# Prompt and sample tokens through mLSTM, paged attention, MLPs and norms

A Trainium2 kernel in raw Bass, and a series of changes to it. Each change is traced through the code, then its result is given.

The kernel carries 256 prompt and 64 sample tokens, stored feature-major in X, through an mLSTM layer, attention over own and paged keys, two MLPs and four layer norms. Weights pass through four raw buffers; the Scalar engine rounds each tile into WH, the Vector engine puts the remainder into WL, and the Tensor engine adds three products per chunk into a PSUM bank. The tiles are counted in s_hi, s_lo, s_mm and the two s_ev semaphores, which order slot and bank reuse. In each norm GpSimd accumulates the sums, the Tensor engine adds them over partitions, the Vector engine forms mu and var, the Scalar engine supplies a first inverse square root and the Vector engine refines it by one Newton step. Only semaphores order the engines; `Own` makes an engine wait for the completion of its own last instruction.

## The inputs

The reference program's inputs, by name, type and shape:

~~~text
x_prompt: float32 [1, 256, 1024]
x_sample: float32 [8, 8, 1024]
state_C: float32 [1, 8, 8, 64, 128]
state_n: float32 [1, 8, 8, 64]
state_m: float32 [1, 8, 8]
cache_k: float32 [80, 128, 8, 128]
cache_v: float32 [80, 128, 8, 128]
page_table: int32 [8, 8]
w_in_a: float32 [1, 1024, 3088]
b_gate_a: float32 [1, 16]
w_out_a: float32 [1, 1024, 1024]
w_q_b: float32 [1, 1024, 1024]
w_out_b: float32 [1, 1024, 1024]
w_kv: float32 [1024, 2048]
w_up: float32 [2, 1024, 4096]
w_down: float32 [2, 4096, 1024]
ln_g: float32 [2, 2, 1024]
ln_b: float32 [2, 2, 1024]
~~~

## The kernel

This version passes the check below. Parts that the changes do not touch are left out, as marked.

~~~python
import numpy as np
import concourse.bass as bass
from concourse import mybir
from contextlib import ExitStack
F32 = mybir.dt.float32
F32R = mybir.dt.float32r
I32 = mybir.dt.int32
ALU = mybir.AluOpType
ACT = mybir.ActivationFunctionType
AX = mybir.AxisListType
DM = 1024
NC8 = DM // 128
TP, TS = 256, 64
T = TP + TS
RING = 12
NB, LS = 8, 8
H = 8
DK = 64
PAGES = 8
PG = 128
NPG = NB * PAGES
BIG = 1.0e30
ALPHA = 4.0 ** 0.25
EPS = 1e-5
QSCALE = 128.0 ** -0.5
Q_QK, Q_V, Q_O, Q_WOA, Q_MLP0, Q_WK, Q_WV, Q_WQ, Q_WOB, Q_MLP1, N_QUADS = 0, 1, 2, 3, 4, 12, 13, 14, 15, 16, 24
SIDE_BY_SIDE = (Q_MLP0, Q_WK, Q_MLP1)
UPS = [Q_MLP0 + 2 * g for g in range(4)] + [Q_MLP1 + 2 * g for g in range(4)]
ACT_QUADS = sorted([Q_QK, Q_V, Q_O, Q_WK, Q_WV, Q_WQ] + UPS)
NT = 8 * N_QUADS
RAW, SPL = 4, 4
SLOPES = [2.0 ** -(h + 1) for h in range(H)]
def constants():
# ... lines 34 to 56 left out
    key = np.tile(np.arange(PAGES * PG) - PAGES * PG, (128, 1)).astype(np.float32)
# ... lines 58 to 64 left out
    n = np.tile(np.arange(4) + 1.0, (128, 2)).astype(np.float32)
# ... lines 66 to 72 left out
def bcast(ap, axis, n):
    v = ap.unsqueeze(axis)
    shape = list(v.shape)
    shape[axis] = n
    return v.to_broadcast(shape)
class Own:
    def __init__(self, eng, sem):
        self.eng, self.sem, self.n, self.shift = eng, sem, 0, 0
    def __call__(self, ins):
        self.n += 1
        ins.then_inc(self.sem, 1)
        self.eng.wait_ge(self.sem, self.shift + self.n)
def evac(t):
    q = t // 8
    mine = q in ACT_QUADS
    before = sum(1 for x in range(q) if (x in ACT_QUADS) == mine)
    return (0 if mine else 1), 8 * before + t % 8 + 1
def build(nc, x_prompt, x_sample, state_C, state_n, state_m, cache_k, cache_v, page_table,
# ... lines 91 to 94 left out
    with ctx:
        at = [nc.sbuf_base + (-nc.sbuf_base) % 64]
        top = nc.sbuf_usable_end
        def put(name, shape, dt=F32, where=at):
            size = 4 * int(np.prod(shape[1:]))
            t = nc.alloc_sbuf_tensor_at(name, shape, dt, offset=where[0])
            where[0] += size + (-size) % 32
            assert where[0] <= top, (name, where[0], top)
            return t
        raw2_at = at[0] + 2 * 8192
        raw = [put(f"raw{i}", [128, 8, 256]) for i in range(RAW)]
        WH = [put(f"w_hi{i}", [128, 8, 128], F32R) for i in range(SPL)]
        WL = [put(f"w_lo{i}", [128, 8, 128], F32R) for i in range(SPL)]
        X = put("x", [128, NC8, T])
        xh_at = at[0]
        XH = put("x_hi", [128, NC8, T], F32R)
        XL = put("x_lo", [128, NC8, T], F32R)
        qk_at = [at[0]]
        hh_at = at[0]
        HH = put("h_hi", [128, NC8, T], F32R)
        HL = put("h_lo", [128, NC8, T], F32R)
        QA = put("q_attn", [128, H, T], F32, qk_at)
        KA = put("k_attn", [128, H, T], F32, qk_at)
        VT = put("v_tok", [128, 3, DM])
        FR = [put(f"fm{i}", [128, T]) for i in range(2)]
        fs_at = at[0]
        FS = [put(f"sq{i}", [128, T]) for i in range(2)]
        A1 = put("sum_x", [128, T])
        A2 = put("sum_xx", [128, T])
        SQ = put("xx", [128, T])
        base = put("base", [128, 268])
        ident, ones, bmask = base[:, 0:128], base[:, 128:256], base[:, 256:264]
        bmask4 = base[:, 264:268]
        lnT = put("ln_cols", [128, 64])
        bg = put("b_gate", [40, 1])
        table = put("page_table", [1, NB * PAGES], I32)
        phase_const = [at[0]]
        cat = put("attn_tables", [128, 384 + 1024 + 256 + 2 + 8])
        dist, keys, bias_own = cat[:, 0:384], cat[:, 384:1408], cat[:, 1408:1664]
        slope, nidx = cat[:, 1664:1666], cat[:, 1666:1674]
        cml = put("mlstm_tables", [128, 448 + 2 * T], F32, phase_const)
        n0 = put("n0", [8, H * DK], F32, phase_const)
        assert phase_const[0] <= at[0]
        phase = at[0]
        a = [phase]
        C0 = put("C", [128, 4, NB, 128], F32, a)
        ewk = [a[0]]
        E = [put(f"decay{i}", [128, 448], F32, a) for i in range(2)]
        W = [put(f"weight{i}", [128, 448], F32, a) for i in range(2)]
        wsK = put("wsk", [128, 3, 512], F32, a)
        wgraw = put("wg_raw", [128, 8, 16], F32, ewk)
        WGH = put("wg_hi", [128, 8, 128], F32R, ewk)
        WGL = put("wg_lo", [128, 8, 128], F32R, ewk)
        lnN = put("ln_rows", [64, 128], F32, ewk)
        assert ewk[0] <= a[0]
        wk2 = [a[0] - 6144 - 7168]
# ... lines 151 to 159 left out
        CQ = put("state_times_q", [128, 4, 128], F32, cq_at)
# ... lines 161 to 166 left out
        R = [put(f"row{i}", [8, T], F32, a) for i in range(6)]
# ... lines 168 to 176 left out
        KT = [put(f"k_turned{i}", [128, H, 256], F32, b_) for i in range(2)]
        pt_at = [phase]
        PT = [put(f"probs_turned{i}", [128, 16, 128], F32, pt_at) for i in range(2)]
# ... lines 180 to 189 left out
        L = [put(f"logits{i}", [128, 2, PAGES * PG], F32, b_) for i in range(2)]
        PL = [put(f"p_logit{i}", [128, 384], F32, pr) for i in range(2)]
        PTt = [put(f"p_turned{i}", [128, 384], F32, pr) for i in range(2)]
        pst = put("p_stats", [128, 8 * 8], F32, pr)
        ON = []
# ... lines 195 to 198 left out
        YO = [put(f"y_out{i}", [128, 3, 256], F32, yo_at) for i in range(4)]
        KO = [put(f"turned{i}", [128, 3, 128], F32, ko_at) for i in range(2)]
# ... lines 201 to 203 left out
        QZ = [put("q_padded0", [128, H, 4, 32], F32, b_), put("q_padded1", [128, H, 4, 32], F32, free_at)]
        PTo.insert(0, put("own_turned0", [64, 2, 128], F32, b_))
        PO = put("own_probs", [128, 2, 2, 64], F32, b_)
        sm = put("soft_small", [128, 2, 56], F32, b_)
        AT = put("attn_prompt", [128, H, TP], F32, b_)
        AO = put("attn_sample", [128, H, TS], F32, b_)
        ps = [ctx.enter_context(nc.psum_tensor(f"ps{i}", [128, 512], F32)) for i in range(8)]
        def sem(name):
            return ctx.enter_context(nc.semaphore(name))
# ... lines 213 to 257 left out
        SCORE_BANK = (4, 7, 5, 6)
        TURN_BANK = (2, 3, 0, 2)
        def dense_bank(t):
            if t % 8 == 4 and t // 8 in (Q_MLP0, Q_MLP1):
                return ps[5]
            return ps[9 - t % 8] if t % 8 in (2, 3) and t // 8 in SIDE_BY_SIDE else ps[t % 2]
        def c_bank(j, half):
            return ps[6 - 2 * (j % 2) + half]
        def soft(G):
            return sm[:, G, 0:8], sm[:, G, 8:10], sm[:, G, 10:20]
        def page_banks(P):
            return (2, 3) if P >= 6 and P % 2 else (0, 1)
        block = ctx.enter_context(nc.Block())
        def lhs_k(w):
            return w.rearrange("(k p) n -> p k n", p=128)
        win = w_in_a[0]
        def wsrc(u):
            q, j = u // 4, u % 4
            c = 256 * j
            w, c0 = {Q_QK: (win, 0), Q_V: (win, 1024), Q_O: (win, 2048), Q_WOA: (w_out_a[0], 0),
                     Q_WK: (w_kv, 0), Q_WV: (w_kv, 1024), Q_WQ: (w_q_b[0], 0), Q_WOB: (w_out_b[0], 0)}[q]
            return lhs_k(w[:, c0 + c:c0 + c + 256])
        def y_copy(m, odd, eng, copy, done):
            n = 2 * m + odd
            eng.wait_ge(s_yt, n + 1)
            c = slice(128 * odd, 128 * odd + 128)
            copy(YO[m][:, 0:2, c], ps[4 + n % 4][:, 0:256].rearrange("p (t c) -> p t c", t=2))
            copy(YO[m][0:64, 2, c], ps[4 + n % 4][0:64, 256:384]).then_inc(done, 1)
        @block.sync
        def _(sp):
            def load_unit(u, src, more=0):
                if isinstance(more, int) and u < RAW:
                    pass
                else:
                    sp.wait_ge(s_lo, 2 * (u - RAW) + 2 + 2 * more)
                sp.dma_start(raw[u % RAW][:, :, :], src).then_inc(s_raw[u % RAW], 16)
            sp.dma_start(base[:, :], c_base).then_inc(s_base, 16)
            sp.dma_start(VT[:, 0:2, :], x_prompt[0].rearrange("(t p) c -> p t c", p=128)).then_inc(s_x, 16)
# ... lines 296 to 305 left out
            load_unit(3, wsrc(3))
            sp.dma_start(lnN[0:32, :], ln_g.rearrange("l w (c p) -> (l w c) p", p=128)).then_inc(s_ln, 16)
            sp.dma_start(lnN[32:64, :], ln_b.rearrange("l w (c p) -> (l w c) p", p=128)).then_inc(s_ln, 16)
            sp.dma_start(n0[:, :], state_n[0].rearrange("b h k -> b (h k)")).then_inc(s_n0, 16)
            sp.dma_start(table[:, :], page_table.rearrange("b p -> (b p)").unsqueeze(0)).then_inc(s_tab, 16)
# ... lines 311 to 316 left out
            def mlp_loads(first, m):
                with sp.Fori(0, 4) as g:
                    for j in range(4):
                        load_unit(4 * first + j, lhs_k(w_up[m][:, bass.ds(g * 1024 + 256 * j, 256)]), 8 * g)
                    for j in range(4):
                        load_unit(4 * first + 4 + j,
                                  lhs_k(w_down[m][bass.ds(g * 1024, 1024), 256 * j:256 * j + 256]), 8 * g)
# ... lines 324 to 365 left out
            for m in range(4):
                sp.wait_ge(s_yA, m + 1)
                sp.wait_ge(s_yD, m + 1)
                sp.dma_start(y_prompt[0, :, 256 * m:256 * m + 256].rearrange("(t p) d -> p t d", p=128),
                             YO[m][:, 0:2, :]).then_inc(s_yp, 16)
            sp.wait_ge(s_yp, 16 * 4)
        @block.tensor
        def _(pe):
            mm = nc.tensor.matmul
            def dense(t, hi, lo, chunk_ready=None, turn=0, ev_shift=0):
                if t >= 2 and dense_bank(t) in (ps[0], ps[1]):
                    e, n = evac(t - 2)
                    pe.wait_ge(s_ev[e], n + ev_shift)
                pe.wait_ge(s_lo, t + 1 + 16 * turn)
                out = dense_bank(t)[:, 0:T]
                for k in range(8):
                    if chunk_ready is not None:
                        pe.wait_ge(*chunk_ready(k))
                    mm(out, WH[t % SPL][:, k, :], hi[:, k, :], start=(k == 0), stop=False)
                    mm(out, WH[t % SPL][:, k, :], lo[:, k, :], start=False, stop=False)
                    last = mm(out, WL[t % SPL][:, k, :], hi[:, k, :], start=False, stop=(k == 7))
                last.then_inc(s_mm, 1)
            def dense3(t0, hi, lo, chunks, turn=0, ev_shift=0):
                for i in range(2):
                    e, n = evac(t0 + i - 2)
                    pe.wait_ge(s_ev[e], n + ev_shift)
                for k in range(8):
                    pe.wait_ge(s_xl, chunks + k + 1)
                    for i in range(3):
                        t = t0 + i
                        if k == 0:
                            pe.wait_ge(s_lo, t + 1 + 16 * turn)
                        out = dense_bank(t)[:, 0:T]
                        mm(out, WH[t % SPL][:, k, :], hi[:, k, :], start=(k == 0), stop=False)
                        mm(out, WH[t % SPL][:, k, :], lo[:, k, :], start=False, stop=False)
                        last = mm(out, WL[t % SPL][:, k, :], hi[:, k, :], start=False, stop=(k == 7))
                        if k == 7:
                            last.then_inc(s_mm, 1)
            def turn3(bank, src):
                nc.tensor.transpose(bank[:, 0:128], src[:, 0:128], ident)
                nc.tensor.transpose(bank[:, 128:256], src[:, 128:256], ident)
                return nc.tensor.transpose(bank[0:64, 256:384], src[:, 256:320], ident)
            pe.wait_ge(s_base, 16)
            pe.wait_ge(s_x, 32)
            for n in range(8):
                if n >= 2:
                    pe.wait_ge(s_xf, n - 1)
                c = slice(128 * n, 128 * n + 128)
                bank = ps[2 + n % 2]
                nc.tensor.transpose(bank[:, 0:128], VT[:, 0, c], ident)
                nc.tensor.transpose(bank[:, 128:256], VT[:, 1, c], ident)
                nc.tensor.transpose(bank[:, 256:320], VT[0:64, 2, c], ident[0:64, 0:64]).then_inc(s_xt, 1)
            pe.wait_ge(s_gl, 1)
            for k in range(8):
                pe.wait_ge(s_xl, k + 1)
                mm(ps[5][:, 0:T], WGH[:, k, :], XH[:, k, :], start=(k == 0), stop=False)
                mm(ps[5][:, 0:T], WGH[:, k, :], XL[:, k, :], start=False, stop=False)
                last = mm(ps[5][:, 0:T], WGL[:, k, :], XH[:, k, :], start=False, stop=(k == 7))
            last.then_inc(s_gp, 1)
            for n in range(8):
                dense(8 * Q_QK + n, XH, XL)
            pe.wait_ge(s_n0, 16)
            for j in range(4):
                last = nc.tensor.transpose(ps[7][:, 352 + 8 * j:360 + 8 * j], n0[:, 128 * j:128 * j + 128],
                                           ident[0:8, 0:8])
            pe.wait_ge(s_ln, 32)
            nc.tensor.transpose(ps[4][:, 0:64], lnN[:, :], ident[0:64, 0:64]).then_inc(s_lnt, 1)
            pe.wait_ge(s_ws, 1)
            for i in range(3):
                w = 128 if i < 2 else 64
                nc.tensor.transpose(ps[7][0:w, 8 * i:8 * i + 8], R[4][:, 128 * i:128 * i + w], ident[0:8, 0:8])
                nc.tensor.transpose(ps[7][0:w, 24 + 8 * i:32 + 8 * i], R[5][:, 128 * i:128 * i + w], ident[0:8, 0:8])
            pe.wait_ge(s_aex, 2)
            nc.tensor.transpose(ps[7][0:8, 48:56], ael, ident[0:8, 0:8])
            for j in range(4):
                s = sel[:, (8 + j) * 128:(9 + j) * 128]
# ... lines 442 to 456 left out
            for n in range(8):
# ... lines 458 to 460 left out
                if n >= 1:
                    pe.wait_ge(*((s_ev[0]), evac(8 * Q_V + n - 1)[1]))
                    if n == 1:
                        pe.wait_ge(s_lnc, 1)
                    if n >= 3:
                        pe.wait_ge(s_vc, n - 2)
                    turn3(ps[4 + (n - 1) % 2], FR[(n - 1) % 2]).then_inc(s_vt, 1)
            pe.wait_ge(s_ev[0], evac(8 * Q_V + 7)[1])
            pe.wait_ge(s_vc, 6)
            turn3(ps[4 + 7 % 2], FR[7 % 2]).then_inc(s_vt, 1)
            pe.wait_ge(s_ml, 32)
            pe.wait_ge(s_col, 1)
            for h in range(H):
                j, r = h // 2, slice(64 * (h % 2), 64 * (h % 2) + 64)
                hs = sel[:, 128 * h:128 * h + 128]
                S, MB, EM, DEN, NUM = ps[2], ps[3], ps[4], ps[5], ps[6 + h % 2]
# ... lines 477 to 493 left out
                c = slice(128 * h, 128 * h + 128)
                def weighted(dst, v0, v1, v2):
                    mm(dst[:, 0:256], v0, w[:, 0:256], start=True, stop=True)
                    mm(dst[:, 128:256], v1, w[:, 256:384], start=False, stop=True, skip_group_check=True)
                    mm(dst[:, 256:320], v2, w[:, 384:448], start=False, stop=True, skip_group_check=True)
# ... lines 499 to 508 left out
            def state_step(n):
                if n < 2:
                    pe.wait_ge(s_W, H)
                    for i in (2 * n, 2 * n + 1):
                        if i >= 2:
                            pe.wait_ge(s_wk, 2 * i - 2)
                        turn3(ps[2 + i % 2], kT[:, i, :]).then_inc(s_kt, 1)
                if n == 2:
                    pe.wait_ge(s_wk, 8)
# ... lines 518 to 523 left out
                    for q in range(2):
                        mm(ps[4][0:1, :], ones[:, 0:1], wsK[:, q, :], start=(q == 0), stop=(q == 1))
                    mm(ps[5][0:8, :], bmask[0:64, :], wsK[0:64, 2, :], start=True, stop=True).then_inc(s_np, 1)
                if 3 <= n < 7:
                    j = n - 3
# ... lines 529 to 545 left out
            def ln_stats(l):
                if l == 0:
                    pe.wait_ge(s_nadd, 2)
                q = (Q_WOA, Q_WK - 1, Q_WOB, N_QUADS - 1)[l]
                pe.wait_ge(s_st, l + 1)
                mm(ps[2][:, 0:T], ones, A1[:, :], start=True, stop=False)
                mm(ps[3][:, 0:T], ones, A2[:, :], start=True, stop=False)
                pe.wait_ge(s_ev[1], evac(8 * q + 7)[1])
                mm(ps[2][:, 0:T], ones, X[:, 7, :], start=False, stop=True).then_inc(s_lnp, 1)
                pe.wait_ge(s_sq7, l + 1)
                mm(ps[3][:, 0:T], ones, FS[0][:, :], start=False, stop=True).then_inc(s_lnp, 1)
            def mlp(q0, xl0, hl0):
                up0, dn0 = 8 * q0, 8 * q0 + 8
                def down(g):
                    for n in range(8):
                        dense(dn0 + n, HH, HL, (lambda k: (s_hl, hl0 + k + 1 + 8 * g)) if n == 0 else None, g, 8 * g)
                dense3(up0, XH, XL, xl0)
                for n in range(3, 8):
                    dense(up0 + n, XH, XL)
                down(0)
                with pe.Fori(1, 4) as g:
                    for n in range(8):
                        dense(up0 + n, XH, XL, None, g, 8 * g)
                    down(g)
# ... lines 570 to 572 left out
            def kv_turn(i):
# ... lines 574 to 580 left out
                if i >= 2:
                    pe.wait_ge(*((s_tc, i - 1) if i < 10 else (s_tv, i - 9)))
                turn3(ps[4 + i % 2], src).then_inc(s_tp, 1)
            dense3(8 * Q_WK, XH, XL, 16)
            kv_turn(0)
# ... lines 586 to 592 left out
            def p_scores(h):
                if h >= 1:
                    pe.wait_ge(s_pmx, h)
                pe.wait_ge(s_ev[0], evac(8 * Q_WQ + h)[1])
                mm(ps[2][:, 0:128], QA[:, h, 0:128], KA[:, h, 0:128], start=True, stop=True)
                mm(ps[2][:, 128:384], QA[:, h, 128:256], KA[:, h, 0:256], start=True, stop=True).then_inc(s_pS, 1)
            def p_turn(h):
# ... lines 600 to 604 left out
                nc.tensor.transpose(ps[3][:, 128:256], pl[:, 128:256], ident)
                nc.tensor.transpose(ps[3][:, 256:384], pl[:, 256:384], ident).then_inc(s_pT, 1)
            def p_out(h):
                pe.wait_ge(s_pTc, h + 1)
# ... lines 609 to 684 left out
            def o_bank(G, bb):
                return ps[4 + 2 * G + bb // 2]
# ... lines 687 to 730 left out
            for G in range(2):
                probs_turn(G)
                own_values(G)
                for bb in range(4):
                    page_values(G, bb)
                    if G == 1 and bb == 0:
                        out_turn(0)
            out_turn(1)
            for n in range(8):
                dense(8 * Q_WOB + n, XH, XL, (lambda k: (s_xl, 24 + k + 1)) if n == 0 else None)
            ln_stats(2)
            mlp(Q_MLP1, 32, 40)
            ln_stats(3)
            for n in range(8):
                pe.wait_ge(s_t, 15 + n // 2 + 1)
                if n % 2:
                    pe.wait_ge(s_F, n // 2 + 1)
                if n >= 4:
                    pe.wait_ge((s_yA, s_yD)[n % 2], n // 2 - 1)
                turn3(ps[4 + n % 4], X[:, n, :]).then_inc(s_yt, 1)
        @block.scalar
        def _(act):
            A = nc.scalar.activation
            own = Own(act, s_a)
            def split(t, turn=0):
                u = t // 2
                if t % 2 == 0:
                    act.wait_ge(s_raw[u % RAW], 16 * (u // RAW + 1) + 32 * turn)
                if t >= SPL:
                    act.wait_ge(s_mm, t - SPL + 1 + 16 * turn)
                A(WH[t % SPL][:, :, :], raw[u % RAW][:, :, 128 * (t % 2):128 * (t % 2) + 128], ACT.Copy)\
                    .then_inc(s_hi, 1)
            def tile(t, turn=0):
                act.wait_ge(s_mm, t + 1 + 16 * turn)
                return dense_bank(t)[:, 0:T]
            act.wait_ge(s_gw, 16)
            act.wait_ge(s_gz, 1)
            A(WGH[:, :, 0:8], wgraw[:, :, 0:8], ACT.Copy)
            A(WGH[:, :, 32:40], wgraw[:, :, 8:16], ACT.Copy).then_inc(s_gh, 1)
            for n in range(8):
                act.wait_ge(s_xf, n + 1)
                A(XH[:, n, :], X[:, n, :], ACT.Copy).then_inc(s_xh, 1)
                if n in (3, 5):
                    split((n - 3) // 2)
            split(2)
            split(3)
            def rows_log():
                act.wait_ge(s_gabs, 1)
                own(A(R[2][:, :], R[2][:, :], ACT.Exp, scale=-1.0))
                A(R[2][:, :], R[2][:, :], ACT.Ln, bias=1.0).then_inc(s_gln, 1)
            def rows_exp():
                act.wait_ge(s_mt, 1)
                A(R[1][:, :], R[1][:, :], ACT.Exp, scale=-1.0).then_inc(s_emn, 1)
                act.wait_ge(s_wsl, 1)
                A(R[5][:, :], R[5][:, :], ACT.Exp).then_inc(s_ws, 1)
                act.wait_ge(s_al, 2)
                A(atr[:, :], atr[:, :], ACT.Exp).then_inc(s_aex, 1)
                A(ael, ael, ACT.Exp).then_inc(s_aex, 1)
            for n in range(8):
                t = 8 * Q_QK + n
# ... lines 791 to 796 left out
                else:
                    A(kT[:, n - 4, :], tile(t), ACT.Copy, scale=DK ** -0.5).then_inc(s_ev[0], 1)
                split(t + 4)
            for n in range(8):
# ... lines 801 to 811 left out
            def h_rounded(h):
                act.wait_ge(s_hg, h + 1)
                A(HH[:, h, :], hg[:, :], ACT.Copy).then_inc(s_hh, 1)
            def abs_den(h):
                act.wait_ge(s_den, h + 1)
                if h >= 2:
                    act.wait_ge(s_hg, h - 1)
                A((A1, A2)[h % 2][:, :], ps[5][:, 0:T], ACT.Abs).then_inc(s_abs, 1)
            for h in range(H):
# ... lines 821 to 826 left out
                A(e[:, 256:384], e[:, 256:384], ACT.Exp, bias=cols[:, 8 + h:9 + h], scale=-1.0)
                A(e[0:64, 384:448], e[0:64, 384:448], ACT.Exp, bias=cols[0:64, 16 + h:17 + h], scale=-1.0)\
                    .then_inc(s_E, 1)
                o = tile(t)
                if h >= 2:
                    act.wait_ge(s_pd, h - 1)
                A(eo[h % 2][:, :], o, ACT.Exp, scale=-1.0).then_inc(s_ev[0], 1)
                act.wait_ge(s_emp, h + 1)
                if h >= 1:
                    act.wait_ge(s_pd, h)
                A(emS[:, :], ps[4][:, 0:T], ACT.Copy).then_inc(s_emc, 1)
                if h >= 1:
                    h_rounded(h - 1)
                split(t + 4)
            abs_den(H - 1)
            h_rounded(H - 1)
            outs = [0]
            def store(dst, src):
                act.dma_start(dst, src, allow_slow_non_contiguous=True).then_inc(s_out, 16)
                outs[0] += 1
            for n in range(8):
                t = 8 * Q_WOA + n
                split(t + 4)
                if n == 2:
                    act.wait_ge(s_np, 1)
                    A(npr[:, :], ps[4][0:1, :], ACT.Copy)
                    A(Wst[:, :], ps[3][:, :], ACT.Copy).then_inc(s_nadd, 1)
                    act.wait_ge(s_nadd, 2)
                    for h2 in range(2):
                        act.dma_start(p_C[0, 0].rearrange("(j t) k v -> t k j v", t=2)[h2],
                                      Wst[64 * h2:64 * h2 + 64, :].rearrange("p (j v) -> p j v", j=4)).then_inc(s_po, 16)
                    act.dma_start(p_n[0, 0].rearrange("h k -> (h k)").unsqueeze(0), npr[:, :]).then_inc(s_po, 16)
                    act.dma_start(s_n[0].rearrange("b h k -> b (h k)"), nout[:, :]).then_inc(s_po, 16)
                if n == 1:
                    act.wait_ge(s_nm, 1)
                    store(p_m[0, 0:1, :].rearrange("a h -> h a"), mnew[:, 0:1])
                    store(s_m[0].rearrange("b h -> h b"), mnew[:, 1:9])
            def ln(l, last=False):
                q = (Q_WOA, Q_WK - 1, Q_WOB, N_QUADS - 1)[l]
                act.wait_ge(s_ev[1], evac(8 * q + 7)[1])
                A(FS[0][:, :], X[:, 7, :], ACT.Square).then_inc(s_sq7, 1)
                act.wait_ge(s_var, l + 1)
                own(A(rs[:, :], var[:, :], ACT.Ln))
                A(rs[:, :], rs[:, :], ACT.Exp, scale=-0.5).then_inc(s_rs, 1)
                if not last:
                    for n in range(2):
                        act.wait_ge(s_t, 5 * l + n + 1)
                        A(XH[:, n, :], X[:, n, :], ACT.Copy).then_inc(s_xh, 1)
                for m in range(0 if last else 1, 4):
                    n = 2 * m + 1
                    act.wait_ge(s_t, 5 * l + m + 2 - last)
                    ins = A(X[:, n, :], X[:, n, :], ACT.Identity, bias=lnT[:, 32 + 8 * l + n:33 + 8 * l + n],
                            scale=lnT[:, 8 * l + n:8 * l + n + 1])
                    if last:
                        ins.then_inc(s_F, 1)
                    else:
                        own(ins)
                        A(XH[:, n - 1:n + 1, :], X[:, n - 1:n + 1, :], ACT.Copy).then_inc(s_xh, 2)
            def mlp(q0):
                with act.Fori(0, 4) as g:
                    mlp_round(8 * q0, q0, g, 8)
            def mlp_last(q0):
                with act.Fori(0, 3) as g:
                    mlp_round(8 * q0, q0, g, 8)
                mlp_round(8 * q0, q0, 3, 4)
# ... lines 892 to 914 left out
            def kv_out(i):
                act.wait_ge(s_tp, i + 1)
                if i >= 2:
                    act.wait_ge(s_to[i % 2], 32 * (i // 2))
                A(KO[i % 2][:, 0:2, :], ps[4 + i % 2][:, 0:256].rearrange("p (t c) -> p t c", t=2), ACT.Copy)
                A(KO[i % 2][0:64, 2, :], ps[4 + i % 2][0:64, 256:384], ACT.Copy).then_inc(s_tc, 1)
                act.wait_ge(s_tc, i + 1)
                act.dma_start(p_k[0, :, i, :].rearrange("(t p) d -> p t d", p=128), KO[i % 2][:, 0:2, :])\
                    .then_inc(s_to[i % 2], 16)
                act.dma_start(s_k_rows[:, i, :], KO[i % 2][0:64, 2, :]).then_inc(s_to[i % 2], 16)
            s_k_rows = s_k_d.rearrange("b t h d -> (b t) h d")
            for n in range(8):
# ... lines 927 to 931 left out
            for n in range(8):
                t = 8 * Q_WV + n
                o = tile(t)
                if n >= 2:
                    act.wait_ge(s_tp, 8 + n - 1)
                A(FR[n % 2][:, :], o, ACT.Copy).then_inc(s_ev[0], 1)
                split(t + 4)
                if n == 0:
                    kv_out(7)
            def p_exp(h):
                act.wait_ge(s_pmx, h + 1)
                pl, st = PL[h % 2], pst[:, 8 * h:8 * h + 8]
                A(pl[:, 0:128], pl[:, 0:128], ACT.Exp, bias=st[:, 0:1], accum_out=st[:, 2:3])
                A(pl[:, 128:384], pl[:, 128:384], ACT.Exp, bias=st[:, 1:2], accum_out=st[:, 3:4]).then_inc(s_pex, 1)
            def p_copy(h):
                act.wait_ge(s_pT, h + 1)
                if h >= 2:
                    act.wait_ge(s_pV, h - 1)
                A(PTt[h % 2][:, :], ps[3][:, 0:384], ACT.Copy).then_inc(s_pTc, 1)
# ... lines 951 to 958 left out
            for n in range(8):
                t = 8 * Q_WQ + n
                A(QA[:, n, :], tile(t), ACT.Copy, scale=QSCALE).then_inc(s_ev[0], 1)
                split(t + 4)
                p_step(n - 1)
# ... lines 964 to 974 left out
            def k_copy(P):
                act.wait_ge(s_used, P + 1)
                if P >= 4:
                    act.wait_ge(s_sc, P // 2 - 1)
                A(KT[P // 2 % 2][:, 0:4, 128 * (P % 2):128 * (P % 2) + 128],
                  ps[page_banks(P)[0]][:, :].rearrange("p (h t) -> p h t", h=4), ACT.Copy).then_inc(s_kA, 1)
# ... lines 981 to 1031 left out
            out_copy(1)
            act.wait_ge(s_ao, 2)
            for n in range(8):
                A(XH[:, n, TP:T], AO[:, n, :], ACT.Copy).then_inc(s_xh, 1)
            for n in range(8):
                split(8 * Q_WOB + n + 4)
            ln(2)
            mlp_last(Q_MLP1)
            ln(3, True)
            for m in range(4):
                y_copy(m, 0, act, lambda dst, src: A(dst, src, ACT.Copy), s_yA)
                act.wait_ge(s_yA, m + 1)
                act.wait_ge(s_yD, m + 1)
                act.dma_start(y_sample.rearrange("b t c -> (b t) c")[:, 256 * m:256 * m + 256],
                              YO[m][0:64, 2, :]).then_inc(s_ys, 16)
            act.wait_ge(s_ys, 16 * 4)
            act.wait_ge(s_out, 16 * outs[0])
        @block.vector
        def _(dve):
            V = nc.vector
            own = Own(dve, s_d)
            def split(t, turn=0):
                dve.wait_ge(s_hi, t + 1 + 16 * turn)
                V.tensor_tensor(WL[t % SPL][:, :, :], raw[(t // 2) % RAW][:, :, 128 * (t % 2):128 * (t % 2) + 128],
                                WH[t % SPL][:, :, :].bitcast(F32), ALU.subtract).then_inc(s_lo, 1)
            V.memset(VT[64:128, 2, :], 0.0)
            V.memset(WGH[:, :, :].bitcast(F32), 0.0)
            V.memset(WGL[:, :, :].bitcast(F32), 0.0).then_inc(s_gz, 1)
            def x_rest(n):
                dve.wait_ge(s_xf, n + 1)
                dve.wait_ge(s_xh, n + 1)
                V.tensor_tensor(XL[:, n, :], X[:, n, :], XH[:, n, :].bitcast(F32), ALU.subtract).then_inc(s_xl, 1)
            for n in range(8):
                dve.wait_ge(s_xt, n + 1)
                V.tensor_copy(X[:, n, :], ps[2 + n % 2][:, 0:T]).then_inc(s_xf, 1)
                if n >= 1:
                    x_rest(n - 1)
                if n == 3:
                    dve.wait_ge(s_gh, 1)
                    dve.wait_ge(s_gz, 1)
                    V.tensor_tensor(WGL[:, :, 0:8], wgraw[:, :, 0:8], WGH[:, :, 0:8].bitcast(F32), ALU.subtract)
                    V.tensor_tensor(WGL[:, :, 32:40], wgraw[:, :, 8:16], WGH[:, :, 32:40].bitcast(F32),
                                    ALU.subtract).then_inc(s_gl, 1)
            x_rest(7)
            for t in range(3):
                split(t)
            dve.wait_ge(s_gp, 1)
            for w in W:
                V.memset(w[64:128, 384:448], 0.0)
            dve.wait_ge(s_m0, 48)
            dve.wait_ge(s_ml, 32)
            ends = slice(TP + LS - 1, T, LS)
            starts = slice(TP, T, LS)
            V.tensor_scalar(R[0][:, :], ps[5][0:8, 0:T], bg[0:8, 0:1], None, ALU.add)
            own(V.tensor_scalar(R[1][:, :], ps[5][32:40, 0:T], bg[32:40, 0:1], None, ALU.add))
            V.scalar_tensor_tensor(R[2][:, :], R[1][:, :], -1.0, R[1][:, :], ALU.mult, ALU.max).then_inc(s_gabs, 1)
# ... lines 1088 to 1106 left out
            for n in range(8):
                split(8 * Q_QK + n + 3)
            dve.wait_ge(s_lnt, 1)
            V.tensor_copy(lnT[:, :], ps[4][:, 0:64]).then_inc(s_lnc, 1)
            dve.wait_ge(s_colp, 1)
            c7 = ps[7]
# ... lines 1113 to 1125 left out
            def v_copy(n, done, bank):
                c = slice(128 * n, 128 * n + 128)
                V.tensor_copy(VT[:, 0:2, c], bank[:, 0:256].rearrange("p (t c) -> p t c", t=2))
                V.tensor_copy(VT[0:64, 2, c], bank[0:64, 256:384]).then_inc(done, 1)
# ... lines 1130 to 1151 left out
            def divisor(h):
                d = (A1, A2)[h % 2][:, :]
                dve.wait_ge(s_abs, h + 1)
                dve.wait_ge(s_emc, h + 1)
                own(V.tensor_tensor(d, d, emS[:, :], ALU.max))
                V.scalar_tensor_tensor(d, eo[h % 2][:, :], 1.0, d, ALU.add, ALU.mult).then_inc(s_pd, 1)
# ... lines 1158 to 1164 left out
            def h_rest(h):
                dve.wait_ge(s_hh, h + 1)
                V.tensor_tensor(HL[:, h, :], hg[:, :], HH[:, h, :].bitcast(F32), ALU.subtract).then_inc(s_hl, 1)
# ... lines 1168 to 1179 left out
            h_rest(H - 1)
            def residual(t, turn=0, scale=None):
                n = t % 8
                dve.wait_ge(s_mm, t + 1 + 16 * turn)
# ... lines 1184 to 1221 left out
            def ln(l, last=False):
                dve.wait_ge(s_lnp, 2 * l + 1)
                if l == 0:
                    dve.wait_ge(s_po, 16 * 4)
                own(V.tensor_scalar(mu[:, :], ps[2][:, 0:T], 1.0 / DM, None, ALU.mult))
                own(V.tensor_tensor(tmp[:, :], mu[:, :], mu[:, :], ALU.mult))
                dve.wait_ge(s_lnp, 2 * l + 2)
                own(V.scalar_tensor_tensor(var[:, :], ps[3][:, 0:T], 1.0 / DM, tmp[:, :], ALU.mult, ALU.subtract))
                V.tensor_scalar(var[:, :], var[:, :], 0.0, EPS, ALU.max, ALU.add).then_inc(s_var, 1)
                for m in range(2):
                    pair = X[:, 2 * m:2 * m + 2, :]
                    own(V.tensor_tensor(pair, pair, bcast(mu[:, :], 1, 2), ALU.subtract))
                dve.wait_ge(s_rs, l + 1)
                own(V.scalar_tensor_tensor(tmp[:, :], rs[:, :], -0.5, var[:, :], ALU.mult, ALU.mult))
                own(V.tensor_tensor(tmp[:, :], tmp[:, :], rs[:, :], ALU.mult))
                own(V.scalar_tensor_tensor(rs[:, :], tmp[:, :], 1.5, rs[:, :], ALU.add, ALU.mult))
                def rest(m):
                    dve.wait_ge(s_xh, (8, 16, 32)[l] + 2 * m + 2)
                    V.tensor_tensor(XL[:, 2 * m:2 * m + 2, :], X[:, 2 * m:2 * m + 2, :],
                                    XH[:, 2 * m:2 * m + 2, :].bitcast(F32), ALU.subtract).then_inc(s_xl, 2)
                def gain(n):
                    return V.tensor_scalar(X[:, n, :], X[:, n, :], lnT[:, 8 * l + n:8 * l + n + 1],
                                           lnT[:, 32 + 8 * l + n:33 + 8 * l + n], ALU.mult, ALU.add)
                if not last:
                    for n in range(2):
                        own(V.tensor_tensor(X[:, n, :], X[:, n, :], rs[:, :], ALU.mult))
                        gain(n).then_inc(s_t, 1)
                    for n in range(2):
                        dve.wait_ge(s_xh, (8, 16, 32)[l] + n + 1)
                        V.tensor_tensor(XL[:, n, :], X[:, n, :], XH[:, n, :].bitcast(F32), ALU.subtract)\
                            .then_inc(s_xl, 1)
                for m in range(0 if last else 1, 4):
                    pair = X[:, 2 * m:2 * m + 2, :]
                    if m >= 2:
                        dve.wait_ge(s_pc, 2 * l + m - 1)
                    own(V.tensor_tensor(pair, pair, bcast(rs[:, :], 1, 2), ALU.mult))
                    gain(2 * m).then_inc(s_t, 1)
                    if m >= 2 and not last:
                        rest(m - 1)
                if not last:
                    rest(3)
# ... lines 1263 to 1285 left out
            for n in range(8):
                split(8 * Q_WV + n + 3)
                if n >= 1:
                    dve.wait_ge(s_tp, 8 + n)
                    v_copy(n - 1, s_tv, ps[4 + (n - 1) % 2])
            dve.wait_ge(s_at, 16)
# ... lines 1292 to 1299 left out
            def p_norm(h):
                dve.wait_ge(s_pex, h + 1)
                pl, st = PL[h % 2], pst[:, 8 * h:8 * h + 8]
                own(V.reciprocal(st[:, 4:6], st[:, 2:4]))
                V.tensor_scalar(pl[:, 0:128], pl[:, 0:128], st[:, 4:5], None, ALU.mult).then_inc(s_pnm, 1)
                V.tensor_scalar(pl[:, 128:384], pl[:, 128:384], st[:, 5:6], None, ALU.mult).then_inc(s_pnm, 1)
            def p_step(i):
                if 0 <= i < H:
                    p_max(i)
                if 0 <= i < H:
                    p_norm(i)
            for n in range(8):
                split(8 * Q_WQ + n + 3)
                if n == 0:
                    dve.wait_ge(s_tp, 16)
                    v_copy(7, s_tv, ps[5])
                p_step(n - 1)
            p_step(7)
            def k_copy(P):
                dve.wait_ge(s_used, P + 1)
                if P >= 4:
                    dve.wait_ge(s_sc, P // 2 - 1)
                V.tensor_copy(KT[P // 2 % 2][:, 4:8, 128 * (P % 2):128 * (P % 2) + 128],
                              ps[page_banks(P)[1]][:, :].rearrange("p (h t) -> p h t", h=4)).then_inc(s_kD, 1)
            def parts(G):
                s = sm[:, G, :]
                return s[:, 22:30], s[:, 30:38], s[:, 38:46], s[:, 46:48], s[:, 48:50], s[:, 50:52], s[:, 52:54]
# ... lines 1327 to 1334 left out
            def block_max(G):
                _, mxb, _, omx, _, _, _ = parts(G)
                dve.wait_ge(s_Lr, 4 * G + 4)
                V.tensor_reduce(mxb, L[G][:, :, :].rearrange("p a (n k) -> p (a n) k", n=4), AX.X, ALU.max)
                own(V.tensor_reduce(omx, PO[:, G, :, :], AX.X, ALU.max))
# ... lines 1340 to 1389 left out
            for i in range(2):
                dve.wait_ge(s_to[i], 32 * 4)
            dve.wait_ge(s_sc, 32)
            for c in (0, 2, 1, 3):
# ... lines 1394 to 1402 left out
            for n in range(8):
                dve.wait_ge(s_xh, 8 * 3 + n + 1)
                V.tensor_tensor(XL[:, n, TP:T], AO[:, n, :], XH[:, n, TP:T].bitcast(F32), ALU.subtract)\
                    .then_inc(s_xl, 1)
            dve.wait_ge(s_al2, 16)
            for n in range(8):
# ... lines 1409 to 1415 left out
            for m in range(4):
                y_copy(m, 1, dve, V.tensor_copy, s_yD)
        @block.gpsimd
        def _(pool):
            G = nc.gpsimd
            own = Own(pool, s_p)
            def sums(l, q, n):
                pool.wait_ge(s_ev[1], evac(8 * q + n)[1])
                if n == 0:
                    G.tensor_copy(A1[:, :], X[:, 0, :])
                    own(G.tensor_tensor(A2[:, :], X[:, 0, :], X[:, 0, :], ALU.mult))
                else:
                    own(G.tensor_tensor(SQ[:, :], X[:, n, :], X[:, n, :], ALU.mult))
                    G.tensor_tensor(A1[:, :], A1[:, :], X[:, n, :], ALU.add)
                    own(G.tensor_tensor(A2[:, :], A2[:, :], SQ[:, :], ALU.add))
                if n == 6:
                    G.tensor_copy(SQ[:, 0:1], A2[:, 0:1]).then_inc(s_st, 1)
            def centred(l):
                pool.wait_ge(s_var, l + 1)
                for m in range(2, 4):
                    pair = X[:, 2 * m:2 * m + 2, :]
                    G.tensor_tensor(pair, pair, bcast(mu[:, :], 1, 2), ALU.subtract).then_inc(s_pc, 1)
            def scaled(l):
                for m in range(4):
                    pair = X[:, 2 * m:2 * m + 2, :]
                    pool.wait_ge(s_xl, (8, 16, 32)[l] + 2 * m + 2)
                    G.tensor_scalar(pair, pair, ALPHA, 1.0, ALU.mult, ALU.mult).then_inc(s_al2, 2)
            own(G.memset(aqZ[:, :, :, :], 0.0))
            pool.wait_ge(s_bc, 1)
            for b in range(NB):
                ins = G.tensor_copy(aqZ[:, :, b, 8 * (b % 4):8 * (b % 4) + 8], aqT[:, :, 8 * b:8 * b + 8])
            ins.then_inc(s_aqz, 1)
            pool.wait_ge(s_mm, 8 * Q_O + 8)
            pool.wait_ge(s_vc, 8)
            for h in range(H):
                G.tensor_tensor(Vm[:, h, :, :], bcast(VT[0:64, 2, 128 * h:128 * h + 128], 1, 4),
                                bcast(bmask4[0:64, :], 2, 128), ALU.mult).then_inc(s_vm, 1)
            for n in range(7):
                sums(0, Q_WOA, n)
            centred(0)
            scaled(0)
            for n in range(7):
                sums(1, Q_WK - 1, n)
            centred(1)
            scaled(1)
            for group in range(2):
                G.memset(QZ[group][:, :, :, :], 0.0).then_inc(s_qzz, 1)
            for n in range(7):
                sums(2, Q_WOB, n)
            centred(2)
            scaled(2)
            for n in range(7):
                sums(3, N_QUADS - 1, n)
            centred(3)
INS = ["x_prompt", "x_sample", "state_C", "state_n", "state_m", "cache_k", "cache_v", "page_table", "w_in_a",
       "b_gate_a", "w_out_a", "w_q_b", "w_out_b", "w_kv", "w_up", "w_down", "ln_g", "ln_b"]
OUTS = [(1, TP, DM), (NB, LS, DM), (1, 1, H, DK, 128), (1, 1, H, DK), (1, 1, H), (1, TP, H, 128), (1, TP, H, 128),
        (1, NB, H, DK, 128), (1, NB, H, DK), (1, NB, H), (NB, LS, H, 128), (NB, LS, H, 128)]
def kernel(**inputs):
# ... lines 1475 to 1480 left out
    for name, a in named.items():
        arrays[f"in_{name}_dram"] = a
        args.append(nc.dram_tensor(f"in_{name}_dram", a.shape, mybir.dt.from_np(a.dtype), kind="ExternalInput").ap())
    for i, shape in enumerate(OUTS):
        args.append(nc.dram_tensor(f"out_{i}_dram", shape, F32, kind="ExternalOutput").ap())
# ... lines 1486 to 1489 left out
~~~

## The check

Each version is built for the chip and then run in the instruction-level simulator with its race detector on. The run must end, and the outputs must be finite and agree with the reference within bounds. A version can fail by a data race (a PSUM bank conflict among them), a semaphore race, a deadlock, NaN or inf, wrong values, a read of memory that it has not written, or a refusal by the build. The simulator fills memory that was never written with NaN and refuses most reads of bytes that still belong to an earlier tile.

## Change 1, to the kernel above

~~~diff
--- before.py
+++ after.py
@@ -127,6 +127,7 @@
         bmask4 = base[:, 264:268]
         lnT = put("ln_cols", [128, 64])
         bg = put("b_gate", [40, 1])
+        mhalf = put("minus_half", [128, 1])
         table = put("page_table", [1, NB * PAGES], I32)
         phase_const = [at[0]]
         cat = put("attn_tables", [128, 384 + 1024 + 256 + 2 + 8])
@@ -865,9 +866,6 @@
                 q = (Q_WOA, Q_WK - 1, Q_WOB, N_QUADS - 1)[l]
                 act.wait_ge(s_ev[1], evac(8 * q + 7)[1])
                 A(FS[0][:, :], X[:, 7, :], ACT.Square).then_inc(s_sq7, 1)
-                act.wait_ge(s_var, l + 1)
-                own(A(rs[:, :], var[:, :], ACT.Ln))
-                A(rs[:, :], rs[:, :], ACT.Exp, scale=-0.5).then_inc(s_rs, 1)
                 if not last:
                     for n in range(2):
                         act.wait_ge(s_t, 5 * l + n + 1)
@@ -1432,6 +1430,7 @@
                     G.tensor_copy(SQ[:, 0:1], A2[:, 0:1]).then_inc(s_st, 1)
             def centred(l):
                 pool.wait_ge(s_var, l + 1)
+                G.tensor_tensor(rs[:, :], var[:, :], mhalf[:, 0:1].to_broadcast([128, T]), ALU.pow).then_inc(s_rs, 1)
                 for m in range(2, 4):
                     pair = X[:, 2 * m:2 * m + 2, :]
                     G.tensor_tensor(pair, pair, bcast(mu[:, :], 1, 2), ALU.subtract).then_inc(s_pc, 1)
@@ -1440,6 +1439,7 @@
                     pair = X[:, 2 * m:2 * m + 2, :]
                     pool.wait_ge(s_xl, (8, 16, 32)[l] + 2 * m + 2)
                     G.tensor_scalar(pair, pair, ALPHA, 1.0, ALU.mult, ALU.mult).then_inc(s_al2, 2)
+            own(G.memset(mhalf[:, :], -0.5))
             own(G.memset(aqZ[:, :, :, :], 0.0))
             pool.wait_ge(s_bc, 1)
             for b in range(NB):
~~~

The change moves the inverse square root of var in ln from Ln and Exp on the Scalar engine to one ALU.pow on GpSimd in centred, with its exponent in a new buffer mhalf. Two things are to be checked: whether centred's write of rs is ordered by s_var and s_rs against every read of rs in ln, and whether mhalf holds -0.5 in all partitions at each centred call.

In `ln` the Vector engine's last write of `var` carries the s_var increment, and `pool.wait_ge(s_var, l + 1)` stands before the pow. The pow writes `rs` and increments s_rs; `dve.wait_ge(s_rs, l + 1)` precedes the first read of `rs`. Four `centred` calls give the four increments that l = 0 to 3 need. Every later instruction that reads `rs` is wrapped in `own`, so the reads of one norm have completed before the next norm's s_var lets GpSimd overwrite it. The `ALU.max` with 0.0 and the added EPS keep the base positive. Place one holds.

`put("minus_half", [128, 1])` takes its own 32 padded bytes, because `put` advances `where[0]`. `own(G.memset(mhalf[:, :], -0.5))` is GpSimd's first instruction; it covers 128 partitions and `Own` waits for its completion. The name is new, so no unchanged line writes it, and `to_broadcast([128, T])` only repeats each partition's value along 320 columns. All four calls read -0.5.

Verdict: it passes the check.

Result: the version passed the check.

## Change 2, on top of change 1

~~~diff
--- before.py
+++ after.py
@@ -127,7 +127,6 @@
         bmask4 = base[:, 264:268]
         lnT = put("ln_cols", [128, 64])
         bg = put("b_gate", [40, 1])
-        mhalf = put("minus_half", [128, 1])
         table = put("page_table", [1, NB * PAGES], I32)
         phase_const = [at[0]]
         cat = put("attn_tables", [128, 384 + 1024 + 256 + 2 + 8])
@@ -1430,7 +1429,7 @@
                     G.tensor_copy(SQ[:, 0:1], A2[:, 0:1]).then_inc(s_st, 1)
             def centred(l):
                 pool.wait_ge(s_var, l + 1)
-                G.tensor_tensor(rs[:, :], var[:, :], mhalf[:, 0:1].to_broadcast([128, T]), ALU.pow).then_inc(s_rs, 1)
+                G.tensor_tensor(rs[:, :], var[:, :], bmask[:, 0:1].to_broadcast([128, T]), ALU.pow).then_inc(s_rs, 1)
                 for m in range(2, 4):
                     pair = X[:, 2 * m:2 * m + 2, :]
                     G.tensor_tensor(pair, pair, bcast(mu[:, :], 1, 2), ALU.subtract).then_inc(s_pc, 1)
@@ -1439,7 +1438,6 @@
                     pair = X[:, 2 * m:2 * m + 2, :]
                     pool.wait_ge(s_xl, (8, 16, 32)[l] + 2 * m + 2)
                     G.tensor_scalar(pair, pair, ALPHA, 1.0, ALU.mult, ALU.mult).then_inc(s_al2, 2)
-            own(G.memset(mhalf[:, :], -0.5))
             own(G.memset(aqZ[:, :, :, :], 0.0))
             pool.wait_ge(s_bc, 1)
             for b in range(NB):
~~~

The change removes the buffer mhalf together with its memset and takes the exponent of the ALU.pow in centred from bmask[:, 0:1]. Two things are to be checked: whether bmask[:, 0:1] holds -0.5 in every partition that centred computes, and whether the load of base is ordered before that GpSimd read.

The exponent now comes from the tensor `base`: `bmask` is its columns 256 to 263. A printed matmul, `mm(ps[5][0:8, :], bmask[0:64, :], wsK[0:64, 2, :], start=True, stop=True)`, uses column b to add up the rows of sequence b among 64 sample rows. So column 0 holds 1 for eight tokens and 0 for the other 56. No partition among them holds -0.5, and `rs` starts as `var` or as 1 instead of an inverse root.

`base` is loaded under s_base; `pe.wait_ge(s_base, 16)` opens the Tensor stream, and s_var needs that stream's s_lnp. GpSimd waits for s_var, so the load is ordered. This place holds.

For a start of v, the Newton step gives about -0.5 * v**4, and X takes that factor in those eight partitions. With ALPHA squared equal to 2 and the MLP's output left aside, these eight alone make the next variance near v**9 / 32, or 6.2e9 for an assumed v = 18; a smaller v, such as 2, still grows from norm to norm. Above 5.1e9 the term 0.5 * v**4 exceeds 3.4e38, so `rs` turns infinite.

Verdict: it produces NaN or inf.

Result: the version produced NaN or inf.

~~~text
NonfiniteError: ln_rstd_137 has 16 nonfinite elements, 0.0390625%
~~~

## Change 3, on top of change 1

~~~diff
--- before.py
+++ after.py
@@ -1036,13 +1036,19 @@
             ln(2)
             mlp_last(Q_MLP1)
             ln(3, True)
-            for m in range(4):
-                y_copy(m, 0, act, lambda dst, src: A(dst, src, ACT.Copy), s_yA)
-                act.wait_ge(s_yA, m + 1)
-                act.wait_ge(s_yD, m + 1)
-                act.dma_start(y_sample.rearrange("b t c -> (b t) c")[:, 256 * m:256 * m + 256],
-                              YO[m][0:64, 2, :]).then_inc(s_ys, 16)
-            act.wait_ge(s_ys, 16 * 4)
+            ys = y_sample.rearrange("b t c -> (b t) c")
+            for n in range(8):
+                i = 16 + n
+                act.wait_ge(s_tp, i + 1)
+                act.wait_ge(s_to[n % 2], 32 * 4 + 32 * (n // 2))
+                A(KO[n % 2][:, 0:2, :], ps[4 + n % 2][:, 0:256].rearrange("p (t c) -> p t c", t=2), ACT.Copy)
+                A(KO[n % 2][0:64, 2, :], ps[4 + n % 2][0:64, 256:384], ACT.Copy).then_inc(s_tc, 1)
+                act.wait_ge(s_tc, 8 + n + 1)
+                act.dma_start(y_prompt[0, :, 128 * n:128 * n + 128].rearrange("(t p) d -> p t d", p=128),
+                              KO[n % 2][:, 0:2, :]).then_inc(s_to[n % 2], 16)
+                act.dma_start(ys[:, 128 * n:128 * n + 128], KO[n % 2][0:64, 2, :]).then_inc(s_to[n % 2], 16)
+            for i in range(2):
+                act.wait_ge(s_to[i], 32 * 8)
             act.wait_ge(s_out, 16 * outs[0])
         @block.vector
         def _(dve):
@@ -1055,24 +1061,22 @@
             V.memset(VT[64:128, 2, :], 0.0)
             V.memset(WGH[:, :, :].bitcast(F32), 0.0)
             V.memset(WGL[:, :, :].bitcast(F32), 0.0).then_inc(s_gz, 1)
-            def x_rest(n):
+            for n in range(8):
+                dve.wait_ge(s_xt, n + 1)
+                V.tensor_copy(X[:, n, :], ps[2 + n % 2][:, 0:T]).then_inc(s_xf, 1)
                 dve.wait_ge(s_xf, n + 1)
                 dve.wait_ge(s_xh, n + 1)
                 V.tensor_tensor(XL[:, n, :], X[:, n, :], XH[:, n, :].bitcast(F32), ALU.subtract).then_inc(s_xl, 1)
-            for n in range(8):
-                dve.wait_ge(s_xt, n + 1)
-                V.tensor_copy(X[:, n, :], ps[2 + n % 2][:, 0:T]).then_inc(s_xf, 1)
-                if n >= 1:
-                    x_rest(n - 1)
                 if n == 3:
                     dve.wait_ge(s_gh, 1)
                     dve.wait_ge(s_gz, 1)
                     V.tensor_tensor(WGL[:, :, 0:8], wgraw[:, :, 0:8], WGH[:, :, 0:8].bitcast(F32), ALU.subtract)
                     V.tensor_tensor(WGL[:, :, 32:40], wgraw[:, :, 8:16], WGH[:, :, 32:40].bitcast(F32),
                                     ALU.subtract).then_inc(s_gl, 1)
-            x_rest(7)
             for t in range(3):
                 split(t)
+            dve.wait_ge(s_lnt, 1)
+            V.tensor_copy(lnT[:, :], ps[4][:, 0:64]).then_inc(s_lnc, 1)
             dve.wait_ge(s_gp, 1)
             for w in W:
                 V.memset(w[64:128, 384:448], 0.0)
~~~

The change sends the Scalar engine's final output through KO with s_tp, s_tc and s_to, makes the Vector engine's first loop finish each XL chunk in turn, and adds an earlier copy into lnT. Two things are to be checked: whether s_lnt can reach 1 with only three Vector splits counted in s_lo, and whether the final waits on s_tp and s_yA all have matching increments.

The loop `for t in range(3)` runs three Vector splits with one s_lo increment each, so s_lo is 3 at the new `dve.wait_ge(s_lnt, 1)`. The increment of s_lnt belongs to the transpose of `lnN`, which stands in the Tensor stream behind `dense(8 * Q_QK + n, XH, XL)` for n = 0 to 7. With Q_QK = 0, `dense` for t = 3 asks `pe.wait_ge(s_lo, t + 1 + 16 * turn)`, which is 4.

The fourth increment belongs to split(3), which the Vector engine issues only after the new wait. The Vector engine waits for s_lnt, and the Tensor engine cannot pass tile 3 to give it. The s_gabs increment that `rows_log` awaits is behind the same Vector wait, so the Scalar engine stops there too. Tile 2 already needs `s_ev[0]` at 1, which the Scalar engine gives when it empties tile 0; if `rows_log` is called before that, a place among the lines left out, the Tensor engine stops at tile 2 and the circle closes through the Scalar engine as well.

The final waits hold a second fault. Scalar asks for s_tp at 17, while the final turns increment s_yt; s_yA has lost its increments, yet `sp.wait_ge(s_yA, m + 1)` remains. The circle at start-up is met first, so the kernel deadlocks there.

Verdict: it deadlocks.

Result: the version deadlocked.

~~~text
DeadlockException: Deadlock detected!
simulate(): machine quiescent with 22 timeline(s) still parked — deadlock:
  core 0 I-10286: parked on SemWait { wait: SyncWait { sync_type: semaphore, id: 143, ant_name: Some("pairs_used"), wait_mode: sem_ge_imm, wait_value: Some(1), wait_reg: None }, receive_overhead_ns: 35 }
  core 0 I-10287: parked on DeviceAcquire { device: Engine { engine: Pool, component: WAIT_STAGE }, role: OTHER, parts: DeviceParts { mask: 65535, mode: 0 } }
  core 0 I-10288: parked on DeviceAcquire { device: Engine { engine: Pool, component: WAIT_STAGE }, role: OTHER, parts: DeviceParts { mask: 65535, mode: 0 } }
  core 0 I-10289: parked on DeviceAcquire { device: Engine { engine: Pool, component: WAIT_STAGE }, role: OTHER, parts: DeviceParts { mask: 65535, mode: 0 } }
[cut]
~~~
